# A change to a kernel

A Trainium2 kernel in Tile. Each change is traced through the code before it is run; then its result is given, and at the end why.

## The inputs

From the reference program:

~~~python
D_MODEL = 1024
BATCH = 1
SEQ = 256
DEPTH = 1
HEAD_DIM = 64
MIX_WIDTH = D_MODEL
ATT_HEADS = 8
GDN_HEADS = 8
ATT_WIDTH = ATT_HEADS * HEAD_DIM
GDN_WIDTH = GDN_HEADS * HEAD_DIM
MOBA_BLOCK = 256
MOBA_TOPK = 3
MOBA_QCHUNK = 32
GDN_CHUNK = 64
CONV_WIDTH = 4
D_FF = 4 * D_MODEL
REL_BUCKETS = 32
REL_MAX_EXACT = 16
REL_MAX_DIST = 128
EPS = 1e-6
IN_SIZES = [ATT_WIDTH, ATT_WIDTH, ATT_WIDTH, 3 * GDN_WIDTH, GDN_WIDTH, GDN_HEADS, GDN_HEADS]
IN_COLS = sum(IN_SIZES)
CONV_WIDTH_2 = D_MODEL
CONV_K = 3
RET_HEADS = 4
RET_QK_DIM = D_MODEL // RET_HEADS
RET_V_DIM = 2 * RET_QK_DIM
RET_QK = RET_HEADS * RET_QK_DIM
RET_V = RET_HEADS * RET_V_DIM
CHUNK = 128
ROPE_BASE = 10000.0
D_FF_2 = -(-8 * D_MODEL // (3 * 256)) * 256
IN_SIZES_2 = (CONV_WIDTH_2, CONV_WIDTH_2, CONV_WIDTH_2, RET_QK, RET_QK, RET_V, RET_V, D_MODEL, D_MODEL)
N_IN = sum(IN_SIZES_2)
_drawn_inputs = setup_inputs
def setup_inputs(seed=0):
    out = dict(first_inputs(seed))
    for name, value in second_inputs(seed + 1).items():
        if name != "x":
            out[name + "_2"] = value
    return out
def setup_inputs(seed=0):
    import zlib
    import numpy as np
    out = dict(_drawn_inputs(seed))
    spreads = {}
    factors = {'g_ret_2': 6.306, 'g_ffn_2': 3.732}
    for name, (base, spread) in spreads.items():
        noise = np.random.default_rng([zlib.crc32(name.encode()), seed]).standard_normal(out[name].shape)
        drawn = base * np.exp(spread * noise) if base else spread * noise
        out[name] = __import__('jax').numpy.asarray(drawn.astype(out[name].dtype))
    for name, factor in factors.items():
        out[name] = (out[name] * factor).astype(out[name].dtype)
    return out
~~~

## The kernel

This version passes the check below.

~~~python
import math
from contextlib import ExitStack, contextmanager
import numpy as np
import concourse.bass as bass
import concourse.tile as tile
from concourse import mybir
from concourse._compat import with_exitstack
from concourse.masks import make_identity
F32 = mybir.dt.float32
F32R = mybir.dt.float32r
AF = mybir.ActivationFunctionType
ALU = mybir.AluOpType
AX = mybir.AxisListType
PSUM = bass.MemoryType.PSUM
S = 256
D = 1024
NH = 8
EPS = 1e-6
NEG = -1e30
FF1 = 4096
FF2 = 2816
FUSED = (1,)
OFF = (4, 3)
WT0 = 6
TAIL_DOWN = ((0, 5), (1, 5))
TAIL_FF = 5
TAIL_A = ((0, 4), (1, 4))
TAIL_R = ((0, 3), (1, 3))
TAIL_O = ((0, 5), (1, 5))
YR_OFF = 1
WBUFS = 6
RBUFS = 3
GATE_H = ("sq", "xh", "xh", None, "ln")
GATE_L = ("xs", "xl", "xl", None, "g")
TAIL = 4
FILL = (1.3, 2.6, 3.9, 7.8, 1.3, 2.6, 1.3, 3.9, 3.9, 2.6, 2.6, 7.8, 2.6, 7.8)
BANKS = {"mm": 3, "sd": 3, "at": 2}
SLOTS = {"t": 20, "g": 26, "j": 2, "n": 4, "h": 5, "k": 8}
def shape_constants():
    p = np.arange(128)
    i, c = p % 64, p // 64
    j = np.arange(64)
    f32 = np.float32
    items = {}
    freqs = f32(10000.0) ** (-np.arange(0, 256, 2, dtype=f32) / f32(256))
    ang = np.arange(S, dtype=f32)[None, :] * freqs[:, None].astype(f32)
    items["cos"] = np.cos(ang)
    items["sin"] = np.sin(ang)
    items["tri"] = i[:, None] <= j[None, :]
    items["ones_bd"] = c[:, None] == c[None, :]
    items["ntri"] = -1.0 * ((c[:, None] == c[None, :]) & (p[:, None] <= p[None, :]))
    items["aft"] = (c[:, None] == c[None, :]) & (p[:, None] > p[None, :])
    for s in (16, 32):
        items[f"lev{s}"] = (
            (i[:, None] // (2 * s) == j[None, :] // (2 * s))
            & (i[:, None] % (2 * s) >= s)
            & (j[None, :] % (2 * s) < s)
        )
    items["eye16"] = np.tile((np.arange(16)[:, None] == np.arange(16)[None, :]).reshape(1, 256), (128, 1))
    n = np.arange(S)
    m = np.arange(2)[None, :, None] * 128 + p[:, None, None]
    items["dpos"] = np.maximum(n[None, None, :] - m, 0).reshape(128, -1)
    items["dneg"] = np.maximum(m - n[None, None, :], 0).reshape(128, -1)
    items["rmask"] = (i[:, None] // 16) == np.arange(4)[None, :]
    items["chunk"] = c[:, None] == np.arange(2)[None, :]
    d = np.arange(256)
    big = 16 + (np.log(np.maximum(d, 1).astype(f32) / f32(16)) / f32(math.log(8.0)) * f32(16)).astype(np.int32)
    bucket = np.where(d < 16, d, np.minimum(big, 31))
    hot = np.zeros((128, 256))
    hot[:32] = np.arange(32)[:, None] == bucket[None, :]
    items["hot"] = hot
    order = ("tri", "ones_bd", "ntri", "aft", "chunk", "rmask", "lev16", "lev32", "eye16", "hot",
             "cos", "sin", "dpos", "dneg")
    offs, cols, o = {}, [], 0
    for k in order:
        v = items[k]
        w = v.shape[1]
        if o % 512 + w > 512 or k == "cos":
            cols.append(np.zeros((128, -o % 512), f32))
            o += -o % 512
        offs[k] = (o, w)
        cols.append(v.astype(f32))
        o += w
    return np.ascontiguousarray(np.concatenate(cols, axis=1)), offs
CONST, COFF = shape_constants()
NMIX = COFF["cos"][0] // 512
@with_exitstack
def body(ctx: ExitStack, tc: tile.TileContext, I: dict, cst: bass.AP, out: bass.AP, dbg=None):
    nc = tc.nc
    P = 128
    def dump(name, ap):
        if dbg is not None:
            dbg(name, ap)
    const = ctx.enter_context(tc.tile_pool(name="const", bufs=1))
    wpool = ctx.enter_context(tc.tile_pool(name="wpool", bufs=1))
    xpool = ctx.enter_context(tc.tile_pool(name="xpool", bufs=1))
    small = ctx.enter_context(tc.tile_pool(name="small", bufs=3))
    psum = ctx.enter_context(tc.tile_pool(name="psum", bufs=1, space=PSUM))
    dram = ctx.enter_context(tc.tile_pool(name="dram", bufs=1, space=bass.MemoryType.DRAM))
    uid = [0]
    def nm(s):
        uid[0] += 1
        return f"{s}_{uid[0]}"
    def T2(name, dt=F32, shape=None, tag="t"):
        return xpool.tile(shape or [P, 512], dt, tag=tag, name=nm(name), bufs=SLOTS[tag])
    def G2(name, dt=F32, shape=None):
        return T2(name, dt, shape, "g")
    def T1(name, tag="h"):
        return xpool.tile([P, 256], F32, tag=tag, name=nm(name), bufs=SLOTS[tag])
    def sm(name, n):
        return small.tile([P, n], F32, tag=f"{name}{n}", name=nm(name))
    def bank(tag):
        return psum.tile([P, 512], F32, tag=tag, name=nm(tag), bufs=BANKS[tag])
    def mmps():
        return bank("mm")
    def sdps():
        return bank("sd")
    def atps():
        return bank("at")
    def act(o, i, f, **kw):
        nc.scalar.activation(o, i, f, **kw)
    def tt(o, a, b, op, eng=None):
        (eng or nc.vector).tensor_tensor(o, a, b, op=op)
    def stt(o, a, s, b, op0, op1):
        nc.vector.scalar_tensor_tensor(o, a, s, b, op0=op0, op1=op1)
    MUL, ADD, SUB, MAX = ALU.mult, ALU.add, ALU.subtract, ALU.max
    ones = const.tile([P, P], F32, name="ones")
    nc.vector.memset(ones, 1.0)
    act(ones[:, 0:1], ones[:, 0:1], AF.Square)
    x = xpool.tile([P, 2, D], F32, tag="x", name="x")
    xin = I["x"][0].rearrange("(t p) d -> p t d", p=P)
    def load_x(t):
        for gs in (slice(0, 512), slice(512, D)):
            nc.sync.dma_start(x[:, t, gs], xin[:, t, gs])
    load_x(0)
    last, started = {}, []
    @contextmanager
    def after(what):
        if what in last:
            with tc.issue_after(last[what].ins):
                yield
        else:
            yield
    def row_bcast(name, eng=None):
        a = I[name]
        h = [xpool.tile([P, 512], F32, tag="wb", name=nm("wb"), bufs=4) for _ in range(2)]
        with after("pow"):
            for i in range(2):
                (eng or nc.gpsimd).dma_start(h[i], bass.AP(tensor=a.tensor, offset=a.offset + i * 512,
                                                           ap=[[0, P], [1, 512]]))
        return h
    load_x(1)
    wb_pre = row_bcast("pre_mix_norm", nc.sync)
    ident = const.tile([P, P], F32, name="ident")
    make_identity(nc, ident)
    neghalf = const.tile([P, 32], F32, name="neghalf")
    nc.gpsimd.memset(neghalf, -0.5)
    zero = const.tile([P, 256], F32, name="zero")
    nc.gpsimd.memset(zero, 0.0)
    CT = {}
    def load_consts(first, n):
        for i in range(first, first + n):
            CT[i] = T2("cs") if i else C0
            with after("pow"):
                nc.gpsimd.dma_start(CT[i], cst[:, i * 512:(i + 1) * 512])
    def C(name):
        o, w = COFF[name]
        return CT[o // 512][:, o % 512:o % 512 + w]
    def load_w(w, k0, nk, c0, ncol):
        raw = wpool.tile([P, nk, ncol], F32, tag="raw", name=nm("raw"), bufs=RBUFS)
        nc.sync.dma_start(raw, w[k0 * P:(k0 + nk) * P, c0:c0 + ncol].rearrange("(k p) n -> p k n", p=P))
        H = wpool.tile([P, nk, ncol], F32R, tag="wh", name=nm("wh"), bufs=WBUFS)
        L = wpool.tile([P, nk, ncol], F32R, tag="wl", name=nm("wl"), bufs=WBUFS)
        n = len(started)
        started.append(1)
        with after(GATE_H[n] if n < len(GATE_H) else None):
            act(H, raw, AF.Copy)
        with after(GATE_L[n] if n < len(GATE_L) else None):
            tt(L, raw, H.bitcast(F32), SUB)
        return H, L
    def mm(o, a, b, start=True, stop=True):
        nc.tensor.matmul(o, a, b, start=start, stop=stop)
    def mm3(o, lh, ll, rh, rl, start, stop):
        mm(o, lh, rh, start, False)
        mm(o, lh, rl, False, False)
        mm(o, ll, rh, False, stop)
    class Chan:
        def __init__(self, n, name, tags="tt"):
            self.h, self.l = [], []
            self.grow(n, name, tags)
        def grow(self, n, name, tags):
            self.h += [T2(name + "h", F32R, [P, 2, S], tags[0]) for _ in range(n // 2)]
            self.l += [T2(name + "l", F32R, [P, 2, S], tags[1]) for _ in range(n // 2)]
        def at(self, k, t=None):
            s = slice(0, S) if t is None else slice(t * P, (t + 1) * P)
            return self.h[k // 2][:, k % 2, s], self.l[k // 2][:, k % 2, s]
    def gemm_tok_steps(w, c0, X, evac):
        ps = [mmps() for _ in range(2)]
        for q in range(4):
            H, L = load_w(w, 2 * q, 2, c0, 512)
            for t in range(2):
                for k in range(2):
                    kk = 2 * q + k
                    mm3(ps[t], *X.at(kk, t), H[:, k, :], L[:, k, :], kk == 0, kk == 7)
            if q == 3:
                for t in range(2):
                    evac(t, ps[t])
            yield 2.6
    later = []
    def put_off(f, n):
        later.append([n, f])
    def piece():
        for it in list(later):
            it[0] -= 1
            if it[0] <= 0:
                later.remove(it)
                it[1]()
    def gemm_ch_steps(w, c0, X, evac):
        ps = mmps()
        for f in range(2):
            H, L = load_w(w, 0, 8, c0 + f * P, P)
            o = ps[:, f * 256:(f + 1) * 256]
            for k in range(8):
                XH, XL = X.at(k)
                mm(o, H[:, k, :], XH, k == 0, False)
                mm(o, H[:, k, :], XL, False, False)
                last["step"] = nc.tensor.matmul(o, L[:, k, :], XH, start=False, stop=k == 7)
            if f == 1:
                evac(ps)
            piece()
            yield 2.6
    def gemm_tok(*a):
        for _ in gemm_tok_steps(*a):
            pass
    def gemm_ch(*a):
        for _ in gemm_ch_steps(*a):
            pass
    GS = [slice(0, 512), slice(512, D)]
    class GemmK:
        def __init__(self, w, nk, quarters=False):
            self.w, self.nk, self.k, self.ps, self.held = w, nk, 0, None, {}
            self.cols = GS + [slice(512, 768), slice(768, D)]
            self.parts = ((0, 1), (0, 2, 3) if quarters else (0, 1))
        def load(self, kk):
            if self.ps is None:
                self.ps = [[mmps(), mmps()], [mmps(), atps()]]
                if len(self.parts[1]) == 3:
                    self.ps[1].extend((self.ps[1][1], sdps()))
            if kk not in self.held:
                self.held[kk] = load_w(self.w, kk, 1, 0, D)
            return self.held[kk]
        def use(self, X, kk, t, g):
            H, L = self.load(kk)
            gs = self.cols[g]
            mm3(self.ps[t][g][:, :gs.stop - gs.start], *X.at(kk, t), H[:, 0, gs], L[:, 0, gs],
                kk == 0, kk == self.nk - 1)
        def rows(self, X, t, ks, by_half=False):
            for kk in ks:
                self.load(kk)
            for kk, g in ([(kk, g) for g in self.parts[t] for kk in ks] if by_half
                          else [(kk, g) for kk in ks for g in self.parts[t]]):
                self.use(X, kk, t, g)
        def step(self, X):
            for t in range(2):
                self.rows(X, t, (self.k,))
            self.k += 1
        def finish(self, X, tail=((0, TAIL), (1, TAIL))):
            while self.k < self.nk - sum(c for t, c in tail if t == 0):
                self.step(X)
            at = [self.k, self.k]
            for n, (t, c) in enumerate(tail):
                ks = range(at[t], at[t] + c)
                at[t] += c
                self.rows(X, t, ks, at[t] == self.nk)
            return self.ps
    def gemm_k(w, nk, X, *a):
        return GemmK(w, nk).finish(X, *a)
    def gemm_head(groups, X):
        ps = [[None] * 2 for _ in groups]
        def use(gr, q, t, H, L):
            if q == 0:
                ps[gr][t] = atps() if (gr, t) == (0, 1) else mmps()
            for k in range(2):
                kk = 2 * q + k
                mm3(ps[gr][t], *X.at(kk, t), H[:, k, :], L[:, k, :], kk == 0, kk == 7)
            if q == 3:
                groups[gr][2](t, ps[gr][t])
            piece()
        chunks = [(gr, q) for gr in range(2) for q in range(4)]
        for part in (chunks[:6], chunks[6:]):
            W = [load_w(groups[gr][0], 2 * q, 2, groups[gr][1], 512) for gr, q in part]
            for t in range(2):
                for (gr, q), hl in zip(part, W):
                    use(gr, q, t, *hl)
    def rstd(o, ss, n, dim):
        ms = sm("ms", n)
        nc.vector.tensor_scalar(ms, ss, 1.0 / dim, EPS, op0=MUL, op1=ADD)
        tt(o, ms, neghalf[:, :n], ALU.pow, nc.gpsimd)
    def split_T(ps, X, k0, t, scale=None):
        v = [ps[:, j * 256:(j + 1) * 256].rearrange("p (k n) -> p k n", k=2) for j in range(2)]
        tk = slice(t * P, (t + 1) * P)
        hv = [X.h[k0 // 2 + j][:, :, tk] for j in range(2)]
        lv = [X.l[k0 // 2 + j][:, :, tk] for j in range(2)]
        for j in range(2):
            kw = {} if scale is None else {"scale": scale}
            last["xh"] = nc.scalar.activation(hv[j], v[j], AF.Copy, **kw)
        for j in range(2):
            if scale is None:
                last["xl"] = nc.vector.tensor_tensor(lv[j], v[j], hv[j].bitcast(F32), op=SUB)
            else:
                stt(lv[j], v[j], scale, hv[j].bitcast(F32), MUL, SUB)
    def rms_of(srcs, gate="xs"):
        ss = sm("ss", 2)
        for i in range(2):
            last["sq"] = nc.scalar.activation(T2("junk", tag="j"), srcs[i], AF.Square, scale=1.0 / 32, accum_out=ss[:, i:i + 1])
        ms, r = sm("ms", 1), sm("r", 1)
        with after(gate):
            stt(ms, ss[:, 0:1], EPS, ss[:, 1:2], ADD, ADD)
        last["pow"] = nc.gpsimd.tensor_tensor(r, ms, neghalf[:, :1], op=ALU.pow)
        return r
    def rms_row(xt, wb, fused=False, gate="xs"):
        xs = [T2("xs", tag="n") for _ in range(2)]
        if not fused:
            for i in range(2):
                tt(xs[i], xt[:, GS[i]], wb[i], MUL)
        r = rms_of([xt[:, gs] for gs in GS], gate)
        for i in range(2):
            if fused:
                last["xs"] = nc.vector.scalar_tensor_tensor(xs[i], xt[:, GS[i]], r, wb[i], op0=MUL, op1=MUL)
            else:
                last["xs"] = nc.vector.tensor_scalar(xs[i], xs[i], r, None, op0=MUL)
        return xs
    def rms_T(xt, wb, X, t):
        row_T(rms_row(xt, wb, t in FUSED), X, t)
    def row_T(row, X, t):
        for i, xs in enumerate(row):
            ps = atps() if i else sdps()
            for k in range(4):
                nc.tensor.transpose(ps[:, k * P:(k + 1) * P], xs[:, k * P:(k + 1) * P], ident)
            split_T(ps, X, 4 * i, t)
    def post_norm_add(ps, wb, xt):
        r = rms_of(ps)
        tmp = [T2("pw", tag="n") for _ in range(2)]
        for i in range(2):
            tt(tmp[i], ps[i], wb[i], MUL)
        for i in range(2):
            stt(xt[:, GS[i]], tmp[i], r, xt[:, GS[i]], MUL, ADD)
    xr = [rms_row(x[:, t, :], wb_pre, True, None) for t in range(2)]
    C0 = T2("cs")
    X = Chan(8, "xT")
    for t in range(2):
        row_T(xr[t], X, t)
        last[f"xh{t}"], last[f"xl{t}"] = last["xh"], last["xl"]
    rows = const.tile([P, P], F32, name="rows")
    nc.gpsimd.memset(rows, 0.0)
    gnw_ = I["gdn_norm_w"]
    with after("pow"):
        nc.gpsimd.dma_start(rows[0:48, :], I["conv_w"][0].rearrange("j (f p) -> (j f) p", p=P))
        nc.gpsimd.dma_start(rows[48:72, :], I["w_conv_2"][0].rearrange("j (f p) -> (j f) p", p=P))
        nc.gpsimd.dma_start(rows[72:88, :], I["g_ret_2"][0].rearrange("(f p) -> f p", p=P))
        nc.gpsimd.dma_start(rows[88:89, :], bass.AP(tensor=gnw_.tensor, offset=gnw_.offset, ap=[[0, 2], [1, 64]]))
    chan = const.tile([P, P], F32, name="chan")
    tap1 = lambda j, f: chan[:, j * 12 + f:j * 12 + f + 1]
    tap2 = lambda j, f: chan[:, 48 + j * 8 + f:49 + j * 8 + f]
    gret = lambda f: chan[:, 72 + f:73 + f]
    gnw = chan[:, 88:89]
    def head_scalars(names):
        h = const.tile([P, 8 * 2 if names[0] == "A_log" else 8], F32, name=nm("hs"))
        w = h.shape[1] // 2
        with after("pow"):
            for i, n in enumerate(names):
                a = I[n]
                nc.gpsimd.dma_start(h[:, i * w:(i + 1) * w], bass.AP(tensor=a.tensor, offset=a.offset, ap=[[0, P], [1, w]]))
        return h
    hs = head_scalars(("A_log", "dt_bias"))
    load_consts(0, NMIX)
    def log1p_exp_neg_abs(src, n):
        a, u, w, l, d, rw = (sm("lp" + c, n) for c in "auwldr")
        act(a, src, AF.Abs)
        act(u, a, AF.Exp, scale=-1.0)
        nc.vector.tensor_scalar(w, u, 1.0, None, op0=ADD)
        last["ln"] = nc.scalar.activation(l, w, AF.Ln)
        stt(d, w, -1.0, u, ADD, SUB)
        nc.vector.reciprocal(rw, w)
        tt(d, d, rw, MUL)
        tt(l, l, d, SUB)
        return l
    w_in = I["w_in"][0]
    def h8(ap):
        return ap.rearrange("p (h d) -> p h d", h=8)
    def a4(ap):
        return ap.rearrange("p (a n) -> p a n", a=4)
    def hb(ap):
        return ap[:, :, None].to_broadcast([P, 8, 64])
    def cb(name):
        return C(name)[:, None, :].to_broadcast([P, 8, 64])
    def pe(ap, e):
        return ap.rearrange("p (a e d) -> p a e d", a=4, e=2)[:, :, e, :]
    Y, Z, V = [None] * 6, [None] * 2, [None] * 2
    QT, KT = [None] * 2, [None] * 2
    BIAS, LG, PT = {}, {}, {}
    mix = Chan(0, "mix")
    def qkv(i):
        def conv_evac(ps):
            acc = T2("acc", tag="j")
            y = T2("y", tag="n")
            xp = [ps[:, j * S:(j + 1) * S] for j in range(2)]
            a = [acc[:, j * S:(j + 1) * S] for j in range(2)]
            for j in range(2):
                act(a[j], xp[j], AF.Copy, scale=tap1(3, 2 * i + j))
            for tap, sh in ((2, 1), (1, 2), (0, 3)):
                for j in range(2):
                    stt(a[j][:, sh:], xp[j][:, :S - sh], tap1(tap, 2 * i + j), a[j][:, sh:], MUL, ADD)
            act(y, acc, AF.Silu)
            Y[i] = y.rearrange("p (j n) -> p j n", j=2)
            dump(f"y{i}", y)
        yield from gemm_ch_steps(w_in, 1536 + 256 * i, X, conv_evac)
    def att_in(i):
        def qk_evac(ps):
            s_ = T2("aqk")
            act(s_, ps, AF.Copy)
            (QT if i < 2 else KT)[i % 2] = s_.rearrange("p (a n) -> p a n", a=2)
        yield from gemm_ch_steps(w_in, 256 * i, X, qk_evac)
    def z_in():
        def z_evac(t, ps):
            Z[t] = T2("z")
            act(Z[t], ps, AF.Silu)
        yield from gemm_tok_steps(w_in, 3072, X, z_evac)
    def v_in():
        def v_evac(t, ps):
            V[t] = T2("av")
            act(V[t], ps, AF.Copy)
        yield from gemm_tok_steps(w_in, 1024, X, v_evac)
    vd = dram.tile([8, 512], F32, name="vd")
    def bias_in():
        relT = const.tile([32, 8], F32, name="relT")
        with after("pow"):
            nc.gpsimd.dma_start(relT, I["rel_bias"].rearrange("h b -> b h"))
        vps = sdps()
        mm(vps[:8, :256], relT, C("hot")[:32, :])
        vec = T2("vec", tag="j")
        nc.gpsimd.memset(vec, NEG)
        nc.vector.tensor_copy(vec[:8, 127:383], vps[:8, :256])
        nc.sync.dma_start(vd, vec[:8, :])
    def bias_tile(a, e):
        v = vd[:, :]
        b = T2("bias")
        nc.sync.dma_start(b, bass.AP(tensor=v.tensor, offset=v.offset + (4 * a + e) * 512,
                                       ap=[[1, P], [1024, 2], [1, 256]]))
        BIAS[a, e] = b.rearrange("p (a k) -> p a k", a=2)[:, :, ::-1]
    def logits(a, e):
        er = slice(e * 64, (e + 1) * 64)
        pl0, pl1 = atps(), atps()
        for j in range(2):
            q_, k_ = QT[a][er, j, :], KT[a][er, j, :]
            mm(pl0[:, j * P:(j + 1) * P], q_[:, 0:P], k_[:, 0:P])
            mm(pl1[:, j * S:(j + 1) * S], q_[:, P:S], k_)
        bs = BIAS[a, e]
        lg0, lg1 = T1("lg0", "k"), T2("lg1")
        l0 = lg0.rearrange("p (j k) -> p j k", j=2)
        l1 = lg1.rearrange("p (j k) -> p j k", j=2)
        stt(l0, pl0[:, 0:S].rearrange("p (j k) -> p j k", j=2), 0.125, bs[:, :, P:S], MUL, ADD)
        stt(l1, pl1.rearrange("p (j k) -> p j k", j=2), 0.125, bs, MUL, ADD)
        nm_, sm_, rs_ = sm("nmx", 4), sm("sme", 4), sm("rse", 4)
        nc.vector.tensor_reduce(nm_[:, 0:2], l0, axis=AX.X, op=MAX, negate=True)
        nc.vector.tensor_reduce(nm_[:, 2:4], l1, axis=AX.X, op=MAX, negate=True)
        for j in range(2):
            act(l0[:, j, :], l0[:, j, :], AF.Exp, bias=nm_[:, j:j + 1], accum_out=sm_[:, j:j + 1])
            act(l1[:, j, :], l1[:, j, :], AF.Exp, bias=nm_[:, 2 + j:3 + j], accum_out=sm_[:, 2 + j:3 + j])
        nc.vector.reciprocal(rs_, sm_)
        for j in range(2):
            nc.vector.tensor_scalar(l0[:, j, :], l0[:, j, :], rs_[:, j:j + 1], None, op0=MUL)
            nc.vector.tensor_scalar(l1[:, j, :], l1[:, j, :], rs_[:, 2 + j:3 + j], None, op0=MUL)
        LG[a, e] = l0, l1
        yield 1.3
    def probs_T(a, e):
        l0, l1 = LG[a, e]
        pt0, pt1 = T2("pt0"), T1("pt1", "k")
        pp, pp1 = atps(), atps()
        for j in range(2):
            nc.tensor.transpose(pp[:, j * S:j * S + P], l0[:, j, :], ident)
            nc.tensor.transpose(pp[:, j * S + P:(j + 1) * S], l1[:, j, 0:P], ident)
            nc.tensor.transpose(pp1[:, j * P:(j + 1) * P], l1[:, j, P:S], ident)
        act(pt0, pp, AF.Copy)
        act(pt1, pp1[:, 0:S], AF.Copy)
        PT[a, e] = pt0.rearrange("p (j n) -> p j n", j=2), pt1.rearrange("p (j n) -> p j n", j=2)
        yield 0.7
    def att_out(a):
        mix.grow(2, "mix", "tt")
        po = atps()
        for j in range(2):
            for e in range(2):
                er = slice(e * 64, (e + 1) * 64)
                h = 2 * (2 * a + j) + e
                hc = slice(h * 64, (h + 1) * 64)
                mm(po[er, j * S:(j + 1) * S], V[0][:, hc], PT[a, e][0][:, j, :], True, False)
                mm(po[er, j * S + P:(j + 1) * S], V[1][:, hc], PT[a, e][1][:, j, :], False, True)
        act(mix.h[a], po.rearrange("p (j n) -> p j n", j=2), AF.Copy)
        tt(mix.l[a], po.rearrange("p (j n) -> p j n", j=2), mix.h[a].bitcast(F32), SUB)
        dump(f"oatt{a}", mix.h[a].bitcast(F32).rearrange("p j n -> p (j n)"))
        yield 2.0
    def fill():
        yield from qkv(2)
        yield from qkv(3)
        yield "k"
        yield from qkv(0)
        bias_in()
        yield from qkv(1)
        yield "q"
        yield from qkv(4)
        yield from qkv(5)
        yield "v"
        bias_tile(0, 0)
        yield from att_in(0)
        yield from att_in(2)
        yield from logits(0, 0)
        bias_tile(0, 1)
        yield from att_in(1)
        yield from logits(0, 1)
        bias_tile(1, 0)
        yield from z_in()
        yield "z"
        yield from probs_T(0, 0)
        yield from att_in(3)
        yield from logits(1, 0)
        bias_tile(1, 1)
        yield from probs_T(0, 1)
        yield from v_in()
        yield from logits(1, 1)
        yield from att_out(0)
        yield from probs_T(1, 0)
        yield from w_out_steps(2)
        yield from probs_T(1, 1)
        yield from att_out(1)
    side, passed = fill(), set()
    def go(what):
        while what not in passed if isinstance(what, str) else what > 0:
            c = next(side, None)
            if c is None:
                return
            if isinstance(c, str):
                passed.add(c)
            elif not isinstance(what, str):
                what -= c
    wout = GemmK(I["w_out"][0], 8)
    def w_out_steps(upto):
        while wout.k < upto:
            wout.step(mix)
            yield 2.6
    H, L = load_w(w_in, 0, 8, 3584, 16)
    pab = sdps()
    for k in range(8):
        XH, XL = X.at(k)
        mm(pab[:16, :S], H[:, k, :], XH, k == 0, False)
        mm(pab[:16, :S], H[:, k, :], XL, False, False)
        last["pab"] = nc.tensor.matmul(pab[:16, :S], L[:, k, :], XH, start=False, stop=k == 7)
    go(FILL[0])
    abT = T1("abT")
    last["ab"] = nc.vector.tensor_copy(abT[:16, :S], pab[:16, :S])
    with after("pab"):
        pc = sdps()
        nc.tensor.transpose(pc[:, :P], rows, ident)
    nc.vector.tensor_copy(chan, pc[:, :P])
    pab2 = sdps()
    for t in range(2):
        nc.tensor.transpose(pab2[:, t * 16:(t + 1) * 16], abT[:16, t * P:(t + 1) * P], ident[:16, :16])
    ab = sm("ab", 32)
    nc.vector.tensor_copy(ab, pab2[:, :32])
    ab = ab.rearrange("p (t c) -> p t c", t=2)
    nA = sm("nA", 8)
    with after("xh"):
        act(nA, hs[:, 0:8], AF.Exp)
    xa = sm("xa", 16)
    tt(xa.rearrange("p (t h) -> p t h", t=2), ab[:, :, 0:8], hs[:, None, 8:16].to_broadcast([P, 2, 8]), ADD)
    beta = sm("beta", 16)
    act(beta.rearrange("p (t h) -> p t h", t=2), ab[:, :, 8:16], AF.Exp, scale=-1.0)
    nc.vector.tensor_scalar(beta, beta, 1.0, None, op0=ADD)
    nc.vector.reciprocal(beta, beta)
    sp = log1p_exp_neg_abs(xa, 16)
    stt(sp, xa, 0.0, sp, MAX, ADD)
    g = sm("g", 16)
    last["g"] = nc.vector.scalar_tensor_tensor(
        g.rearrange("p (t h) -> p t h", t=2), sp.rearrange("p (t h) -> p t h", t=2), -1.0,
        nA[:, None, :].to_broadcast([P, 2, 8]), op0=MUL, op1=MUL)
    dump("g", g)
    dump("beta", beta)
    go("k")
    def tile_h(ap, t):
        return ap[:, t * 8:(t + 1) * 8]
    R1 = [G2("R1") for _ in range(2)]
    for t in range(2):
        tt(h8(R1[t]), hb(tile_h(g, t)), cb("tri"), MUL)
    gm = sm("gm", 32)
    tt(gm.rearrange("p (t c h) -> p t c h", t=2, c=2),
       g.rearrange("p (t h) -> p t h", t=2)[:, :, None, :].to_broadcast([P, 2, 2, 8]),
       C("chunk")[:, None, :, None].to_broadcast([P, 2, 2, 8]), MUL)
    EU, EB, EA = [], [], []
    for t in range(2):
        px = sdps()
        mm(px, C("ones_bd"), R1[t], True, False)
        mm(h8(px), C("ntri"), hb(tile_h(g, t)), False, True)
        ea = G2("ea")
        act(ea, px, AF.Abs)
        EA.append(ea)
    pg = sdps()
    mm(pg[:, 0:16], C("ntri"), g)
    mm(pg[:, 16:32], C("aft"), g)
    mm(pg[:, 32:64], ones, gm)
    go(FILL[1])
    def tok_major(i0, t):
        ps = sdps()
        for f in range(4):
            nc.tensor.transpose(ps[:, f * P:(f + 1) * P], Y[i0 + f // 2][:, f % 2, t * P:(t + 1) * P], ident)
        return ps
    def inv_norm(p_, name):
        sq = G2("sq")
        act(sq, p_, AF.Square)
        ss = sm("ss" + name, 8)
        nc.vector.tensor_reduce(ss, h8(sq), axis=AX.X, op=ADD)
        r = sm("rn" + name, 8)
        rstd(r, ss, 8, 1.0)
        return r
    def turned(src):
        ps = sdps()
        for a in range(4):
            nc.tensor.transpose(ps[:, a * P:(a + 1) * P], src[:, a * P:(a + 1) * P], ident)
        return ps
    def pair_products(kt, rt, out, scale):
        ga = sdps(), sdps()
        for c in range(2):
            cr = slice(c * 64, (c + 1) * 64)
            for a in range(4):
                for e in range(2):
                    er = slice(e * 64, (e + 1) * 64)
                    mm(ga[e][cr, a * 64:(a + 1) * 64], a4(kt)[er, a, cr], a4(rt)[er, a, cr])
        for e in range(2):
            tt(pe(out, e), a4(ga[e][:, 0:256]), pe(scale, e), MUL)
    UN, BS = 64 * 65, 16 * 65
    md, td, ud = (dram.tile([128, BS], F32, name=n) for n in ("md", "td", "ud"))
    def in_units(d, t, c):
        d = d[:, :]
        return bass.AP(tensor=d.tensor, offset=d.offset + (16 * t + c) * UN, ap=[[64, 64], [2 * UN, 8], [1, 64]])
    def in_blocks(d):
        d = d[:, :]
        return bass.AP(tensor=d.tensor, offset=d.offset, ap=[[BS, P], [64, 16], [1, 16]])
    KBE, KD, KT_, MM, BL = [], [], [], [], []
    for d in (td, ud):
        nc.sync.dma_start(d[:, :].rearrange("p (r n) -> p r n", r=5),
                          zero[:, None, :208].to_broadcast([P, 5, 208]))
    pk = [tok_major(2, t) for t in range(2)]
    rk = [inv_norm(pk[t], "k") for t in range(2)]
    go(FILL[2])
    kn = [G2("kn") for t in range(2)]
    for t in range(2):
        tt(h8(kn[t]), h8(pk[t]), hb(rk[t]), MUL)
    for t in range(2):
        kt = G2("kt")
        tn = turned(kn[t])
        act(kt, tn, AF.Copy)
        KT_.append(kt)
    for t in range(2):
        ee = G2("ee")
        act(ee, EA[t], AF.Exp, scale=-1.0)
        eb = G2("eb")
        tt(h8(eb), h8(ee), hb(tile_h(beta, t)), MUL, nc.gpsimd)
        eu = G2("eu")
        tt(h8(eu), h8(ee), cb("tri"), MUL, nc.gpsimd)
        EU.append(eu)
        EB.append(eb)
        dump(f"eu{t}", eu)
    EC, ER, GL, FB = sm("ec", 16), sm("er", 16), sm("gl", 32), sm("fb", 16)
    act(EC, pg[:, 0:16], AF.Exp, scale=-1.0)
    act(ER, pg[:, 16:32], AF.Exp)
    act(GL, pg[:, 32:64], AF.Exp)
    tt(FB, beta, EC, MUL)
    go(FILL[3])
    for t in range(2):
        m = G2("m")
        pair_products(KT_[t], KT_[t], m, EB[t])
        MM.append(m)
        for c in range(2):
            nc.sync.dma_start(in_units(md, t, c), h8(m)[c * 64:(c + 1) * 64])
        dump(f"kn{t}", kn[t])
        dump(f"m{t}", m)
    def units(ps, lhs, rhs):
        for h in range(8):
            for c in range(2):
                cr, hc = slice(c * 64, (c + 1) * 64), slice(h * 64, (h + 1) * 64)
                mm(ps[cr, hc], lhs(cr, hc), rhs(cr, hc))
    for t in range(2):
        kbe, kd = G2("kbe"), G2("kd")
        tt(h8(kbe), h8(kn[t]), hb(tile_h(FB, t)), MUL, nc.gpsimd)
        tt(h8(kd), h8(kn[t]), hb(tile_h(ER, t)), MUL, nc.gpsimd)
        KBE.append(kbe)
        KD.append(kd)
    go("q")
    go(FILL[4])
    VB, AT, QDT = [], [], []
    pq = [tok_major(0, t) for t in range(2)]
    rq = [inv_norm(pq[t], "q") for t in range(2)]
    tb_, ub_, mb_, tmp_ = (T1(n) for n in ("tb", "ub", "mb", "tmpb"))
    tb, ub, mb, tmp = (z_.rearrange("p (i j) -> p i j", i=16) for z_ in (tb_, ub_, mb_, tmp_))
    nc.gpsimd.tensor_copy(tb_, C("eye16"))
    nc.sync.dma_start(mb, in_blocks(md))
    for j in range(15):
        n, w = 15 - j, j + 1
        tt(tmp[:, :n, :w], mb[:, j + 1:, j:j + 1].to_broadcast([P, n, w]),
           tb[:, j:j + 1, :w].to_broadcast([P, n, w]), MUL, nc.gpsimd)
        tt(tb[:, j + 1:, :w], tb[:, j + 1:, :w], tmp[:, :n, :w], SUB, nc.gpsimd)
    last["sub"] = nc.gpsimd.tensor_copy(ub, tb.rearrange("p i j -> p j i"))
    nc.sync.dma_start(in_blocks(td), tb)
    nc.sync.dma_start(in_blocks(ud), ub)
    for t in range(2):
        bl = []
        for s in (16, 32):
            b = G2("b")
            with after("sub"):
                tt(h8(b), h8(MM[t]), cb(f"lev{s}"), MUL, nc.gpsimd)
            bl.append(b)
        BL.append(bl)
    go(FILL[5])
    qn, qd = [G2("qn") for t in range(2)], [G2("qd") for t in range(2)]
    for t in range(2):
        fq, fqd = sm("fq", 8), sm("fqd", 8)
        nc.vector.tensor_scalar(fq, rq[t], 0.125, None, op0=MUL)
        tt(fqd, fq, tile_h(EC, t), MUL)
        tt(h8(qn[t]), h8(pq[t]), hb(fq), MUL)
        tt(h8(qd[t]), h8(pq[t]), hb(fqd), MUL)
        dump(f"qn{t}", qn[t])
    qt = []
    for t in range(2):
        qt.append(G2("qt"))
        tn = turned(qn[t])
        act(qt[t], tn, AF.Copy)
        QDT.append(G2("qdt"))
        tn = turned(qd[t])
        act(QDT[t], tn, AF.Copy)
    go(FILL[6])
    for t in range(2):
        at = G2("at")
        pair_products(KT_[t], qt[t], at, EU[t])
        AT.append(at)
        dump(f"at{t}", at)
    go("v")
    go(FILL[7])
    for t in range(2):
        vb = G2("vb")
        tv = tok_major(4, t)
        tt(h8(vb), h8(tv), hb(beta[:, t * 8:(t + 1) * 8]), MUL)
        VB.append(vb)
    go(FILL[8])
    U, T = [None] * 2, [None] * 2
    for t in range(2):
        T[t], U[t] = G2("T"), G2("U")
        for d, o in ((ud, U[t]), (td, T[t])):
            for c in range(2):
                nc.sync.dma_start(h8(o)[c * 64:(c + 1) * 64], in_units(d, t, c))
        dump(f"u16{t}", U[t])
    go(FILL[9])
    for si, s in enumerate((16, 32)):
        q, pt = [None] * 2, [None] * 2
        for t in range(2):
            ps = sdps()
            b, u0 = BL[t][si], U[t]
            units(ps, lambda cr, hc: b[cr, hc], lambda cr, hc: u0[cr, hc])
            q[t] = G2("Q")
            act(q[t], ps, AF.Copy)
        go(FILL[10])
        tn = [None] * 2
        for t in range(2):
            qq, t0 = q[t], T[t]
            if s < 32:
                pt = sdps()
                units(pt, lambda cr, hc: qq[cr, hc], lambda cr, hc: t0[cr, hc])
                tn[t] = G2("T")
                tt(tn[t], t0, pt, SUB)
        for t in range(2):
            qq, t0, u0 = q[t], T[t], U[t]
            pu = sdps()
            units(pu, lambda cr, hc: t0[cr, hc], lambda cr, hc: qq[cr, hc])
            U[t] = G2("U")
            tt(U[t], u0, pu, SUB)
        T = tn
        go(FILL[11])
    for t in range(2):
        dump(f"u{t}", U[t])
    USB, WT = [], []
    for t in range(2):
        pu = sdps()
        units(pu, lambda cr, hc: U[t][cr, hc], lambda cr, hc: VB[t][cr, hc])
        us = G2("us")
        act(us, pu, AF.Copy)
        wt = G2("wt")
        for c in range(2):
            cr = slice(c * 64, (c + 1) * 64)
            pw = sdps()
            for h in range(8):
                hc = slice(h * 64, (h + 1) * 64)
                e, a = h % 2, h // 2
                mm(pw[e * 64:(e + 1) * 64, a * 64:(a + 1) * 64], KBE[t][cr, hc], U[t][cr, hc])
            act(wt[:, c * 256:(c + 1) * 256], pw[:, :256], AF.Copy)
        USB.append(us)
        WT.append(wt.rearrange("p (c a n) -> p c a n", c=2, a=4))
        dump(f"us{t}", us)
        dump(f"wt{t}", wt)
    go("z")
    mixg = Chan(4, "mixg", "gg")
    ST = [G2("st") for _ in range(2)]
    for s_ in ST:
        nc.gpsimd.memset(s_, 0.0)
    def gdn_out(t, po):
        sq = G2("sq")
        act(sq, po, AF.Square)
        ss = sm("oss", 8)
        nc.vector.tensor_reduce(ss, h8(sq), axis=AX.X, op=ADD)
        ro = sm("ro", 8)
        rstd(ro, ss, 8, 64)
        og = G2("og")
        tt(h8(og), h8(po), hb(ro), MUL)
        tt(og, og, Z[t], MUL)
        dump(f"og{t}", og)
        yield
        split_T(turned(og), mixg, 0, t, gnw)
        yield
    late = iter(())
    for t in range(2):
        po = sdps()
        vn = USB[t]
        for c in range(2):
            n = 2 * t + c
            cr = slice(c * 64, (c + 1) * 64)
            So, Sn = ST[(n + 1) % 2], ST[n % 2]
            if n > 0:
                pw = sdps()
                for a in range(4):
                    ac = slice(a * P, (a + 1) * P)
                    mm(pw[cr, ac], WT[t][:, c, a, :], So[:, ac])
                tt(vn[cr, :], vn[cr, :], pw[cr, :], SUB)
                go(FILL[12])
                next(late, None)
            if n < 3:
                pst = sdps()
                for a in range(4):
                    ac = slice(a * P, (a + 1) * P)
                    mm(pst[:, ac], KD[t][cr, ac], vn[cr, ac])
                for e in range(2):
                    er = slice(e * 64, (e + 1) * 64)
                    dv = lambda ap: ap[er, :].rearrange("p (a e d) -> p a e d", a=4, e=2)[:, :, e, :]
                    if n == 0:
                        nc.vector.tensor_copy(dv(Sn), dv(pst))
                    else:
                        glv = GL[er, t * 16 + c * 8:t * 16 + (c + 1) * 8].rearrange("p (a e) -> p a e", e=2)[:, :, e:e + 1]
                        tt(dv(Sn), dv(So), glv.to_broadcast([64, 4, 64]), MUL, nc.gpsimd)
                        tt(dv(Sn), dv(Sn), dv(pst), ADD)
            for a in range(4):
                ac = slice(a * P, (a + 1) * P)
                if n > 0:
                    mm(po[cr, ac], QDT[t][:, a * P + c * 64:a * P + (c + 1) * 64], So[:, ac], True, False)
                for e in range(2):
                    hc = slice((2 * a + e) * 64, (2 * a + e + 1) * 64)
                    mm(po[cr, hc], AT[t][cr, hc], vn[cr, hc], n == 0, n == 0 or e == 1)
            if n < 3:
                go(FILL[13])
                next(late, None)
        late = gdn_out(t, po)
    next(late)
    go(1e9)
    mix.h += mixg.h
    mix.l += mixg.l
    wout.rows(mix, 0, range(wout.k, WT0))
    next(late)
    wout.rows(mix, 0, range(WT0, 8), True)
    wout.rows(mix, 1, range(wout.k, 8))
    ps = wout.ps
    wb1, wb2 = row_bcast("post_mix_norm"), row_bcast("pre_mlp_norm")
    X = Chan(8, "xT")
    for t in range(2):
        post_norm_add(ps[t], wb1, x[:, t, :])
        rms_T(x[:, t, :], wb2, X, t)
    dump("x1", x[:, 0, :])
    hid = Chan(28, "hid", "gt")
    hid.grow(4, "hid", "gg")
    def up_tok(c):
        def evac(t, ps):
            r, hf = G2("relu"), G2("hf")
            act(r, ps, AF.Relu)
            stt(hf, ps, 0.0, r, MAX, MUL)
            put_off(lambda: split_T(turned(hf), hid, 4 * c, t), OFF[0] + t)
        return I["w_up"][0], 512 * c, evac
    gemm_head([up_tok(0), up_tok(1)], X)
    for i in range(4, 16):
        def up_evac(ps, i=i):
            r, hf = G2("relu"), G2("hf")
            act(r, ps, AF.Relu)
            stt(hf, ps, 0.0, r, MAX, MUL)
            hv = hf.rearrange("p (j n) -> p j n", j=2)
            act(hid.h[i], hv, AF.Copy)
            tt(hid.l[i], hv, hid.h[i].bitcast(F32), SUB)
        gemm_ch(I["w_up"][0], 256 * i, X, up_evac)
    load_consts(NMIX, 3)
    dl = head_scalars(("dec_f_2", "dec_b_2"))
    lg = sm("lg", 8)
    lp = log1p_exp_neg_abs(dl, 8)
    stt(lg, dl, 0.0, lp, ALU.min, SUB)
    DEC = []
    for h in range(4):
        dd = T2("dec")
        nc.vector.tensor_scalar(dd, C("dneg"), lg[:, 4 + h:5 + h], None, op0=MUL)
        stt(dd, C("dpos"), lg[:, h:h + 1], dd, MUL, ADD)
        act(dd, dd, AF.Exp)
        DEC.append(dd)
    ps = gemm_k(I["w_down"][0], 32, hid, TAIL_DOWN)
    wb1, wb2 = row_bcast("post_mlp_norm"), row_bcast("g_mix_2")
    X = Chan(8, "xT")
    for t in range(2):
        post_norm_add(ps[t], wb1, x[:, t, :])
        rms_T(x[:, t, :], wb2, X, t)
    dump("x2", x[:, 0, :])
    w2 = I["w_in_2"][0]
    VH = [[None] * 4 for _ in range(2)]
    VL = [[None] * 4 for _ in range(2)]
    def v_in2(h):
        def evac(t, ps):
            VH[t][h], VL[t][h] = G2("vh", F32R), G2("vl", F32R)
            act(VH[t][h], ps, AF.Copy)
            tt(VL[t][h], ps, VH[t][h].bitcast(F32), SUB)
        return w2, 5120 + 512 * h, evac
    gemm_head([v_in2(0), v_in2(1)], X)
    def cos2(n):
        return C(n)[:, None, :].to_broadcast([P, 2, S])
    QR, KR = [], []
    for i in range(8):
        def rot_evac(ps, i=i):
            v = ps.rearrange("p (j n) -> p j n", j=2)
            a_, b_, r_ = T2("ra"), T2("rb"), G2("rot")
            av, bv, rv = (z_.rearrange("p (j n) -> p j n", j=2) for z_ in (a_, b_, r_))
            tt(av, v, cos2("cos"), MUL)
            tt(bv, v, cos2("sin"), MUL)
            tt(rv[:, 0, :], av[:, 0, :], bv[:, 1, :], SUB)
            tt(rv[:, 1, :], bv[:, 0, :], av[:, 1, :], ADD)
            rh, rl = (T2 if i < 4 else G2)("roth", F32R), G2("rotl", F32R)
            act(rh, r_, AF.Copy)
            tt(rl, r_, rh.bitcast(F32), SUB, nc.gpsimd)
            (QR if i < 4 else KR).append([z_.rearrange("p (j n) -> p j n", j=2) for z_ in (rh, rl)])
            dump(f"rot{i}", r_)
        gemm_ch(w2, 3072 + 256 * i, X, rot_evac)
    gemm_tok(*v_in2(2)[:2], X, v_in2(2)[2])
    PH, PL = [], []
    for h in range(4):
        ps = sdps()
        for m in range(2):
            for k in range(2):
                mp = slice(m * P, (m + 1) * P)
                mm3(ps[:, m * S:(m + 1) * S], *(a[:, k, mp] for a in KR[h]), *(a[:, k, :] for a in QR[h]),
                    k == 0, k == 1)
        pf, ph, pl = T2("pf"), T2("ph", F32R), T2("pl", F32R)
        stt(pf, ps, 0.0625, DEC[h], MUL, MUL)
        act(ph, pf, AF.Copy)
        tt(pl, pf, ph.bitcast(F32), SUB)
        PH.append(ph)
        PL.append(pl)
    gemm_tok(*v_in2(3)[:2], X, v_in2(3)[2])
    RN = [[None] * 4 for _ in range(2)]
    yr = Chan(0, "yr", "tg")
    def yr_T(h):
        yr.grow(4, "yr", "tg")
        for j in range(2):
            ps = sdps()
            for i in range(2):
                f = 2 * j + i
                for t in range(2):
                    nc.tensor.transpose(ps[:, i * S + t * P:i * S + (t + 1) * P],
                                        RN[t][h][:, f * P:(f + 1) * P], ident)
            for i in range(2):
                f = 4 * h + 2 * j + i
                v = ps[:, i * S:(i + 1) * S]
                hv, lv = yr.at(f)
                act(hv, v, AF.Copy, scale=gret(f))
                stt(lv, v, gret(f), hv.bitcast(F32), MUL, SUB)
    for h in range(4):
        for t in range(2):
            ps = sdps()
            for m in range(2):
                o = m * S + t * P
                mm3(ps, PH[h][:, o:o + P], PL[h][:, o:o + P], VH[m][h], VL[m][h], m == 0, m == 1)
            st = sm("bst", 6)
            nc.vector.bn_stats(out=st, in_=ps)
            mv = sm("bmv", 2)
            nc.vector.bn_aggr(out=mv, in_=st)
            r, nb = sm("lnr", 1), sm("lnb", 1)
            rstd(r, mv[:, 1:2], 1, 1.0)
            stt(nb, mv[:, 0:1], -1.0, r, MUL, MUL)
            RN[t][h] = T2("rn")
            act(RN[t][h], ps, AF.Identity, scale=r, bias=nb)
            dump(f"rn{t}{h}", RN[t][h])
        def sw_evac(t, ps, h=h):
            s_ = G2("sw")
            act(s_, ps, AF.Silu)
            tt(RN[t][h], RN[t][h], s_, MUL)
        gemm_tok(w2, 7168 + 512 * h, X, sw_evac)
        if h:
            yr_T(h - 1)
    put_off(lambda: yr_T(3), YR_OFF)
    cv = Chan(8, "cv")
    for i in range(4):
        xc = G2("xc")
        gemm_ch(w2, 256 * i, X, lambda ps: act(xc, ps, AF.Copy))
        u = xpool.tile([P, 2, S + 2], F32, tag="cu", name=nm("cu"), bufs=2)
        with after("pow"):
            nc.gpsimd.memset(u, 0.0)
        xv = xc.rearrange("p (j n) -> p j n", j=2)
        gemm_ch(w2, 2048 + 256 * i, X,
                lambda ps: tt(u[:, :, 1:S + 1], ps.rearrange("p (j n) -> p j n", j=2), xv, MUL))
        acc = G2("cacc")
        for j in range(2):
            f = 2 * i + j
            a = acc[:, j * S:(j + 1) * S]
            nc.vector.tensor_scalar(a, u[:, j, 0:S], tap2(0, f), None, op0=MUL)
            for tap in (1, 2):
                stt(a, u[:, j, tap:tap + S], tap2(tap, f), a, MUL, ADD)
        def gb_evac(ps, i=i, acc=acc):
            yf = G2("cy")
            tt(yf, ps, acc, MUL)
            yv = yf.rearrange("p (j n) -> p j n", j=2)
            act(cv.h[i], yv, AF.Copy)
            tt(cv.l[i], yv, cv.h[i].bitcast(F32), SUB)
            dump(f"cy{i}", yf)
        gemm_ch(w2, 1024 + 256 * i, X, gb_evac)
    GT = [[None] * 4 for _ in range(2)]
    for i in range(4):
        def gate_evac(t, ps, i=i):
            GT[t][i] = G2("gt")
            act(GT[t][i], ps, AF.Tanh, scale=0.5)
        gemm_tok(w2, 9216 + 512 * i, X, gate_evac)
    ps = gemm_k(I["w_a_out_2"][0], 8, cv, TAIL_A)
    MA = [[None] * 2 for _ in range(2)]
    for t in range(2):
        for i in range(2):
            MA[t][i] = T2("ma", tag="n")
            stt(MA[t][i], GT[t][i], 1.0, ps[t][i], ADD, MUL)
    ps = gemm_k(I["w_r_out_2"][0], 16, yr, TAIL_R)
    mg = Chan(8, "mg")
    for t in range(2):
        for i in range(2):
            mr = G2("mr")
            stt(mr, GT[t][2 + i], 1.0, ps[t][i], ADD, MUL)
            tt(mr, mr, MA[t][i], ADD)
            pt = sdps()
            for k in range(4):
                nc.tensor.transpose(pt[:, k * P:(k + 1) * P], mr[:, k * P:(k + 1) * P], ident)
            split_T(pt, mg, 4 * i, t, 0.5)
    ps = gemm_k(I["w_o_2"][0], 8, mg, TAIL_O)
    wb1, wb2 = row_bcast("g_ffn_2"), row_bcast("g_final_2")
    X = Chan(8, "xT")
    for t in range(2):
        for i in range(2):
            gs = slice(i * 512, (i + 1) * 512)
            tt(x[:, t, gs], ps[t][i], x[:, t, gs], ADD)
        rms_T(x[:, t, :], wb1, X, t)
    dump("x3", x[:, 0, :])
    hid = Chan(22, "hid", "gt")
    SG = [None] * 2
    def gate_tok(t, ps):
        SG[t] = G2("sg")
        act(SG[t], ps, AF.Silu)
    def ff_tok(t, ps):
        hf = G2("hf")
        tt(hf, ps, SG[t], MUL)
        put_off(lambda: split_T(turned(hf), hid, 0, t), OFF[1] + t)
    gemm_head([(I["w_ff_gate_2"][0], 0, gate_tok), (I["w_ff_up_2"][0], 0, ff_tok)], X)
    for i in range(2, 11):
        sg = G2("sg")
        gemm_ch(I["w_ff_gate_2"][0], 256 * i, X, lambda ps: act(sg, ps, AF.Silu))
        def ff_evac(ps, i=i, sg=sg):
            hf = G2("hf")
            tt(hf, ps, sg, MUL)
            hv = hf.rearrange("p (j n) -> p j n", j=2)
            act(hid.h[i], hv, AF.Copy)
            tt(hid.l[i], hv, hid.h[i].bitcast(F32), SUB)
        gemm_ch(I["w_ff_up_2"][0], 256 * i, X, ff_evac)
    down = GemmK(I["w_ff_down_2"][0], 22, True)
    while down.k < 22 - TAIL_FF:
        down.step(hid)
    end = range(down.k, 22)
    down.rows(hid, 0, end, True)
    ps = down.ps
    for i in range(2):
        tt(x[:, 0, GS[i]], ps[0][i], x[:, 0, GS[i]], ADD)
    for i, xs in enumerate(rms_row(x[:, 0, :], wb2)):
        nc.sync.dma_start(out[0, 0:P, GS[i]], xs)
    down.rows(hid, 1, end, True)
    ss = sm("sse", 3)
    es = [T2("xs", tag="n") for _ in range(2)]
    for n, g in enumerate(down.parts[1]):
        gs = down.cols[g]
        w = gs.stop - gs.start
        xt, cols = x[:, 1, gs], slice(gs.start % 512, gs.start % 512 + w)
        tt(xt, ps[1][g][:, :w], xt, ADD)
        act(T2("junk", tag="j")[:, :w], xt, AF.Square, scale=1.0 / 32, accum_out=ss[:, n:n + 1])
        tt(es[n > 0][:, cols], xt, wb2[n > 0][:, cols], MUL)
        if n == 1:
            ms = sm("mse", 2)
            stt(ms[:, 0:1], ss[:, 0:1], EPS, ss[:, 1:2], ADD, ADD)
    tt(ms[:, 1:2], ms[:, 0:1], ss[:, 2:3], ADD)
    r = sm("r", 1)
    tt(r, ms[:, 1:2], neghalf[:, :1], ALU.pow, nc.gpsimd)
    nc.vector.tensor_scalar(es[0], es[0], r, None, op0=MUL)
    act(es[1], es[1], AF.Copy, scale=r)
    nc.sync.dma_start(out[0, P:S, GS[0]], es[0])
    nc.scalar.dma_start(out[0, P:S, GS[1]], es[1])
_INS = [
    "x", "w_in", "w_out", "conv_w", "A_log", "dt_bias", "gdn_norm_w", "rel_bias", "pre_mix_norm", "post_mix_norm",
    "pre_mlp_norm", "post_mlp_norm", "w_up", "w_down", "g_mix_2", "w_in_2", "w_conv_2", "dec_f_2", "dec_b_2",
    "g_ret_2", "w_a_out_2", "w_r_out_2", "w_o_2", "g_ffn_2", "w_ff_gate_2", "w_ff_up_2", "w_ff_down_2", "g_final_2",
]
_OUTS = [((1, 256, 1024), "float32")]
def kernel(**inputs):
    import numpy as _np
    import concourse.bacc as _bacc
    import concourse.tile as _tile
    from concourse import mybir as _mybir
    from concourse.bass_utils import run_bass_kernel_spmd as _run
    nc = _bacc.Bacc("TRN2", target_bir_lowering=False, num_devices=1)
    arrays, args = {}, {}
    for name in _INS:
        a = _np.ascontiguousarray(inputs[name])
        arrays[f"in_{name}_dram"] = a
        args[name] = nc.dram_tensor(f"in_{name}_dram", a.shape, _mybir.dt.from_np(a.dtype), kind="ExternalInput").ap()
    arrays["in_const_dram"] = CONST
    cst = nc.dram_tensor("in_const_dram", CONST.shape, F32, kind="ExternalInput").ap()
    outs = [
        nc.dram_tensor(f"out_{i}_dram", shape, _mybir.dt.from_np(_np.dtype(dtype)), kind="ExternalOutput").ap()
        for i, (shape, dtype) in enumerate(_OUTS)
    ]
    with _tile.TileContext(nc) as tc:
        body(tc, args, cst, outs[0])
    r = _run(nc, [arrays], core_ids=[0])
    got = tuple(r.results[0][f"out_{i}_dram"] for i in range(len(_OUTS)))
    return got[0]
~~~

## The check

Each version is built for the chip and then run in the instruction-level simulator with its race detector on. The run must end, and the outputs must be finite and agree with the reference within bounds. A version can fail by a data race, a semaphore race, a deadlock, NaN or inf, wrong values, a read of memory that it has not written, or a refusal by the build. The simulator fills memory that was never written with NaN and refuses most reads of bytes that still belong to an earlier tile. Tile gives a tile its slot at its first write; tiles of one tag take their slots in the order in which the code first writes them, while other ready work may be reordered; a deadlock over slots is found when the kernel is built. The race detector takes semaphore waits and drains, with what follows from them, as order. Queue order serves between TensorE's matmuls and transposes, except in the row-tile case below; on another engine it does not order a compute instruction's write after an earlier compute instruction's read, whatever the distance. It also counts as data races, when nothing orders them, two engines on one PSUM bank and 32-partition quadrant, reads included; two matmuls from different row tiles of one tiling mode into one bank and quadrant; and two Pool instructions in which different Q7 cores both read or both write the same 16 partitions, the cores being counted from each operand's start partition. A wait on an engine's compute instruction covers its earlier compute instructions. Most reads of SBUF or PSUM bytes last written under another tensor's name are refused, padding included.

## Change 1, to the kernel above

~~~diff
--- before.py
+++ after.py
@@ -448,13 +448,24 @@
         nc.sync.dma_start(b, bass.AP(tensor=v.tensor, offset=v.offset + (4 * a + e) * 512,
                                        ap=[[1, P], [1024, 2], [1, 256]]))
         BIAS[a, e] = b.rearrange("p (a k) -> p a k", a=2)[:, :, ::-1]
+    LP = {}
+    def logits_mm(a):
+        pl0, pl1 = (atps(), atps()), (mmps(), mmps())
+        for lo in (True, False):
+            for j in range(2):
+                for e in range(2):
+                    er = slice(e * 64, (e + 1) * 64)
+                    q_, k_ = QT[a][er, j, :], KT[a][er, j, :]
+                    if lo:
+                        mm(pl0[e][:, j * P:(j + 1) * P], q_[:, 0:P], k_[:, 0:P])
+                    else:
+                        mm(pl1[e][:, j * S:(j + 1) * S], q_[:, P:S], k_)
+        for e in range(2):
+            LP[a, e] = pl0[e], pl1[e]
     def logits(a, e):
-        er = slice(e * 64, (e + 1) * 64)
-        pl0, pl1 = atps(), atps()
-        for j in range(2):
-            q_, k_ = QT[a][er, j, :], KT[a][er, j, :]
-            mm(pl0[:, j * P:(j + 1) * P], q_[:, 0:P], k_[:, 0:P])
-            mm(pl1[:, j * S:(j + 1) * S], q_[:, P:S], k_)
+        if e == 0:
+            logits_mm(a)
+        pl0, pl1 = LP[a, e]
         bs = BIAS[a, e]
         lg0, lg1 = T1("lg0", "k"), T2("lg1")
         l0 = lg0.rearrange("p (j k) -> p j k", j=2)
@@ -513,20 +524,20 @@
         bias_tile(0, 0)
         yield from att_in(0)
         yield from att_in(2)
+        bias_tile(0, 1)
         yield from logits(0, 0)
-        bias_tile(0, 1)
+        yield from logits(0, 1)
         yield from att_in(1)
-        yield from logits(0, 1)
         bias_tile(1, 0)
         yield from z_in()
         yield "z"
         yield from probs_T(0, 0)
         yield from att_in(3)
+        bias_tile(1, 1)
         yield from logits(1, 0)
-        bias_tile(1, 1)
+        yield from logits(1, 1)
         yield from probs_T(0, 1)
         yield from v_in()
-        yield from logits(1, 1)
         yield from att_out(0)
         yield from probs_T(1, 0)
         yield from w_out_steps(2)
~~~

### Trace

1. The diff, hunk by hunk.
 - Hunk 1a adds a dict `LP` and `logits_mm(a)`. It takes two "at" banks (`pl0`) and two "mm" banks (`pl1`), and issues the eight logit matmuls of a pair with e alternating.
 - Hunk 1b has `logits(a, e)` call `logits_mm(a)` when e is 0 and fetch `LP[a, e]`. Previously it took two "at" banks itself.
 - Hunk 2 reorders `fill`: `bias_tile(0, 1)` precedes `logits(0, 0)`, `logits(0, 1)` precedes `att_in(1)`, `bias_tile(1, 1)` precedes `logits(1, 0)`, and `logits(1, 1)` precedes `probs_T(0, 1)` and `v_in`. Tags touched: "t", "k", "at", "mm" and the small tags of `logits`.

2. Names and producers.
 - `logits_mm(0)` reads `QT[0]`, `KT[0]`. `qk_evac` fills `(QT if i < 2 else KT)[i % 2]`, so `att_in(0)` gives QT[0] and `att_in(2)` gives KT[0]. Both come before `logits(0, 0)`.
 - `logits_mm(1)` needs QT[1] from `att_in(1)` and KT[1] from `att_in(3)`. Both come before `logits(1, 0)`.
 - `logits` is a generator, so its body runs only when reached. `logits(a, 1)` follows `logits(a, 0)` directly in both pairs, so `LP[a, 1]` exists.
 - `LP` collides with no other name; the later `lp` is lower case.

3. Shapes of the matmuls. For lo, `pl0[e][:, j*P:(j+1)*P]` covers columns 0-127 and 128-255. The other pass writes `pl1[e][:, j*S:(j+1)*S]`, columns 0-255 and 256-511. One 2 KiB bank holds 512 fp32, so each fits. The stt reads `pl0[:, 0:S]` and all of `pl1`, exactly what was written. Nothing unwritten is read.

4. Does start=True at j=1 harm the j=0 columns? The Trainium skill's PSUM page states that `first_mm` clears has_written bits over the bank but not data. Each matmul here is its own complete group, so j=0 never accumulates again and its values stay.

5. Row tiles: the order is now j0e0, j0e1, j1e0, j1e1, with operands at partitions 0-63 and 64-127. Adjacent matmuls therefore use different row tiles and may overlap. Do two of them reach one bank and quadrant? e=0 writes `pl0[0]`, `pl1[0]` and e=1 writes `pl0[1]`, `pl1[1]`. These are four tiles, each one bank, all live together, so four banks. Within a bank only one row tile writes. The interleaving meets no shared bank.

6. What about a bank's previous owner from another row tile? A slot passes on only after the old tile's accessors, the ACT or DVE evacuation included. That evacuation waited for the old matmuls, and the new matmul waits for the evacuation. This is semaphore order rather than queue order. The same holds when `att_in(1)` takes a bank after `pl1`: it waits for the evacuation of that bank's old tile.

7. Is there an "mm" deadlock? There are three banks. When `logits_mm(0)` runs, `att_in(2)` has evacuated its tile at f == 1, before its last yield. `fill` is the only user of "mm" here, and the main line between `go` calls uses `sdps()`.
 - `pl1[0]`, `pl1[1]` occupy two, and both are released by stts that need only the matmuls and the bias. `att_in(1)` wants one, then `z_in` two.
 - For pair 1: `z_in` is evacuated, `att_in(3)` is evacuated, `pl1` takes two, then `v_in` takes two after them.
 - `wout` takes three "mm" and one "at" only at `w_out_steps(2)`, after `logits(1, 1)`, `v_in` and `att_out(0)`. It does not hold banks during either `logits_mm`.

8. Is there an "at" deadlock? There are two banks. The `pl0` pair fills both. First writes are pl0[0] then pl0[1], and neither stt is needed for the other's write. The next user, `probs_T(0, 0)`, waits for both stts, whose inputs are all earlier. Before `logits_mm(1)` stands `probs_T(0, 0)`, whose `pp`, `pp1` are released by two copies to `pt0`, `pt1`. From `att_out(0)` on, the "at" order is unchanged apart from the absence of logits tiles between.

9. The "t" count, 20 slots. CONST: the offsets put lev16 at 512, hot at 1024, cos at 1536, so NMIX is 3. X takes 8 tiles (4 h, 4 l) and constants 3; the hot tile is done after `bias_in`, leaving 10.
 - bias00 11, QT0 12, KT0 13, bias01 14, lg1_00 15; bias00 leaves, 14; lg1_01 15; bias01, QT0, KT0 leave, 12.
 - QT1 13, bias10 14, Z 16, pt0_00 17, lg1_00 leaves 16, KT1 17, bias11 18, lg1_10 19, bias10 leaves 18, lg1_11 19; bias11, QT1, KT1 leave, 16.
 - pt0_01 17, lg1_01 leaves 16, V 18. Then X ends its reads and eight slots come free before `mix` grows.
 The peak is 19, and would be 20 even with the hot tile still held. No first write depends on a later release.

10. "k" has 8 slots: lg0_00, lg0_01, pt1_00, lg0_10, lg0_11, pt1_01 at most six even without releases, and pt1 of pair 1 comes after `probs_T` has freed some. Small tags nmx4, sme4, rse4 hold three each and each `logits` call uses one.

11. The moved `bias_tile` DMAs read `vd`. `bias_in` writes `vd` from `vec` in the earlier part of `fill`, and the DRAM tile is tracked, so the read waits for that DMA. Being moved earlier keeps them after `bias_in`. Their slots are free by the count in step 9, so the SP queue, which also carries weight loads, is not blocked on later work.

12. Do the `go` markers still deliver what the main line needs? "k", "q", "v" lie before the changed region. "z" still follows `z_in`, so Z is set before `gdn_out`. `go(1e9)` empties the rest. The yields keep their values; only their places shift. The `load_w` gates cover the first five loads, before the changed region, so they are untouched.

13. Engine legality: the stt has one PSUM input, with `bs` in SBUF. PE writes PSUM from SBUF operands whose partitions (0 or 64) match on both sides. DVE reads `pl0[0]` and `pl1[0]` while PE may still write only other banks. No shared bank exists between engines without a wait.

14. Weighing: no fault was found. The riskiest new access is the alternating row-tile matmuls with the two `pl1` tiles drawn from "mm". It is closed by `pl0, pl1 = (atps(), atps()), (mmps(), mmps())`, which gives each row tile its own banks, and by `wout` not yet holding "mm". The forecast is a pass; the residual risk lies in slot scheduling.

Verdict before the run: it passes the check (chance of passing: 91 in 100).

### Result

The version passed the check.

## Why change 1 passed

A near version failed with a data race:

~~~text
PsumBankConflict: PSUM bank conflict (core 0): PE WRITE(at_213_1132) and the earlier PE WRITE(at_213_1132) both use PSUM bank 3, partitions 0-31, and nothing orders them: the earlier instruction is PE instruction #492 and engine PE is only synchronized with PE instructions through #491. PSUM collision: two Tensor Engine matmuls from different row tiles (stationary operands at SBUF partitions 0 and 64, tiling mode 64x128) write the same PSUM bank quadrant (partitions 0-127 and 0-127) without ordering. The PE array runs different row tiles of one tiling mode concurrently; on trn2 this is NRT error 1004 (PSUM_COLLISION) at 4 or more fp32 columns per matmul and silently wrong sums at 1-2 columns [cut]
~~~

From that version to this one:

~~~diff
--- before.py
+++ after.py
@@ -451,5 +451,5 @@
     LP = {}
     def logits_mm(a):
-        pl0, pl1 = atps(), (atps(), mmps())
+        pl0, pl1 = (atps(), atps()), (mmps(), mmps())
         for lo in (True, False):
             for j in range(2):
@@ -458,9 +458,9 @@
                     q_, k_ = QT[a][er, j, :], KT[a][er, j, :]
                     if lo:
-                        mm(pl0[:, e * S + j * P:e * S + (j + 1) * P], q_[:, 0:P], k_[:, 0:P])
+                        mm(pl0[e][:, j * P:(j + 1) * P], q_[:, 0:P], k_[:, 0:P])
                     else:
                         mm(pl1[e][:, j * S:(j + 1) * S], q_[:, P:S], k_)
         for e in range(2):
-            LP[a, e] = pl0[:, e * S:(e + 1) * S], pl1[e]
+            LP[a, e] = pl0[e], pl1[e]
     def logits(a, e):
         if e == 0:
@@ -471,5 +471,5 @@
         l0 = lg0.rearrange("p (j k) -> p j k", j=2)
         l1 = lg1.rearrange("p (j k) -> p j k", j=2)
-        stt(l0, pl0.rearrange("p (j k) -> p j k", j=2), 0.125, bs[:, :, P:S], MUL, ADD)
+        stt(l0, pl0[:, 0:S].rearrange("p (j k) -> p j k", j=2), 0.125, bs[:, :, P:S], MUL, ADD)
         stt(l1, pl1.rearrange("p (j k) -> p j k", j=2), 0.125, bs, MUL, ADD)
         nm_, sm_, rs_ = sm("nmx", 4), sm("sme", 4), sm("rse", 4)
~~~

The easiest place to break was the bank that the matmuls of each `e` write. `logits_mm` alternates `e` innermost, so neighbouring matmuls take operands at partitions 0-63 and 64-127, two row tiles that the PE array can run at once. The rule, from the message and the Trainium skill's PSUM page, is that two row tiles of one tiling mode may not write one bank and quadrant without ordering. Queue order does not supply that.

`pl0, pl1 = (atps(), atps()), (mmps(), mmps())` gives each `e` its own banks. Each `bank()` tile is `[P, 512]` fp32, one full 2 KiB bank, so four live tiles occupy four banks.

The near version had `pl0, pl1 = atps(), (atps(), mmps())` and wrote `pl0[:, e * S + j * P:e * S + (j + 1) * P]`. Both row tiles then shared one bank, in disjoint columns. Its message reports two PE writes of `at_213_1132` in bank 3, stationary operands at partitions 0 and 64, tiling mode 64x128, with nothing ordering the later one after the earlier, #492. The pair is likely an `e=0` and an `e=1` matmul of the `lo` pass. `pl1` was already separate there.

In the kernel before the change, each `logits(a, e)` call took its own banks for a single `e`. Slots suffice too: `wout` takes its "mm" banks only after `logits(1, 1)`. The chip was not run.

The trace in hindsight. The forecast was right. Step 5 decided it: it asked whether the alternating row tiles meet in one bank and closed it with the four separate tiles. Step 6 closed bank reuse by the evacuation waits. One clause of step 8 is false: "apart from the absence of logits tiles between". In the old `fill`, `logits(1, 1)` already stood before `att_out(0)`, so from `att_out(0)` on the order is the same and no logits tile went missing. The slot counts recount correctly: a peak of 19 of 20 in "t", and six of eight in "k" before pair 1's `pt1`. The pass settles the residual doubt in step 14 about slot scheduling, for the build and the simulator.

To carry over. When matmuls with operands at partitions 0 and 64 are interleaved in one tiling mode, check that no two row tiles write one PSUM bank and quadrant without ordering; disjoint columns of one bank are not enough.
